# A change to a kernel

A Trainium2 kernel in raw Bass. Each change is traced through the code before it is run; then its result is given, and at the end why.

## The inputs

From the reference program:

~~~python
D_MODEL = 1024
BATCH = 1
SEQ = 256
DEPTH = 2
N_A_LAYERS = DEPTH // 2
N_B_LAYERS = DEPTH - N_A_LAYERS
D_FF = ((8 * D_MODEL // 3) + 127) // 128 * 128
CONV_WIDTH = 31
HEAD_DIM = 128
N_HEADS = D_MODEL // HEAD_DIM
MOBA_BLOCK = 256
MOBA_TOPK = 3
Q_CHUNK = 32
RMS_EPS = 1e-6
LN_EPS = 1e-5
MACARON_WEIGHT = 0.5
NEG_INF = -1e30
GRID_W = 64
NORM_EPS = 1e-6
NA_HEADS = 8
NA_HEAD_DIM = 64
NA_WIDTH = NA_HEADS * NA_HEAD_DIM
NA_KH_MAX = 8
NA_KW = 16
SSD_D_INNER = D_MODEL
SSD_HEAD_DIM = 64
SSD_HEADS = SSD_D_INNER // SSD_HEAD_DIM
SSD_GROUPS = 4
SSD_STATE = 128
SSD_CONV = 4
SSD_CHUNK = 128
SSD_CONV_DIM = SSD_D_INNER + 2 * SSD_GROUPS * SSD_STATE
DT_MIN = 0.001
DT_MAX = 0.1
EVEN_SPLITS = [NA_WIDTH, 2 * NA_WIDTH, 3 * NA_WIDTH,
               3 * NA_WIDTH + SSD_D_INNER,
               3 * NA_WIDTH + SSD_D_INNER + SSD_CONV_DIM]
EVEN_IN_WIDTH = 3 * NA_WIDTH + SSD_D_INNER + SSD_CONV_DIM + 2 * SSD_HEADS
EVEN_MIX_WIDTH = NA_WIDTH + SSD_D_INNER
def setup_inputs(seed=0):
    out = dict(first_inputs(seed))
    for name, value in second_inputs(seed + 1).items():
        if name != "x":
            out[name + "_2"] = value
    return out
def setup_inputs(seed=0):
    import zlib
    import numpy as np
    out = dict(_drawn_inputs(seed))
    spreads = {}
    factors = {'ffn_norm_post': 3.133,
     'kv_norm': 3.862,
     'even_mix_norm_2': 4.556,
     'na_q_norm_2': 8.0,
     'na_k_norm_2': 8.0,
     'na_rel_bias_2': 8.0,
     'ssd_conv_b_2': 8.0,
     'ssd_D_2': 200.0,
     'ssd_out_norm_2': 6.736,
     'odd_mix_norm_2': 8.0,
     'gqa_q_norm_2': 8.0,
     'gqa_k_norm_2': 8.0,
     'ffn_norm_2': 5.234}
    for name, (base, spread) in spreads.items():
        noise = np.random.default_rng([zlib.crc32(name.encode()), seed]).standard_normal(out[name].shape)
        drawn = base * np.exp(spread * noise) if base else spread * noise
        out[name] = __import__('jax').numpy.asarray(drawn.astype(out[name].dtype))
    for name, factor in factors.items():
        out[name] = (out[name] * factor).astype(out[name].dtype)
    return out
~~~

## The kernel

This version passes the check below. Parts that the changes do not touch are left out, as marked.

~~~python
from contextlib import ExitStack
import numpy as np
import concourse.bass as bass
from concourse import mybir
F32 = mybir.dt.float32
F32R = mybir.dt.float32r
ACT = mybir.ActivationFunctionType
ALU = mybir.AluOpType
AX = mybir.AxisListType
D = 1024
FF = 2816
NJ = FF // 256
# ... lines 13 to 17 left out
WINDOW = 160
NF = WINDOW // 2
BIG = 1.0e33
NEG = -1.0e30
GAINS = (["pre00", "post00", "mixpre0", "mixpost0", "pre01", "post01", "pre10", "post10",
# ... lines 23 to 35 left out
DFT = {"main": 0, "tail": WINDOW, "taps": 2 * WINDOW, "back": 3 * WINDOW}
N_DFT = 3 * WINDOW + 256
def fourier():
    w = 2 * np.pi * (np.arange(NF) + 0.5) / WINDOW
# ... lines 40 to 47 left out
    c[0:NF, DFT["back"]:] = np.concatenate([np.cos(a), -np.sin(a)], axis=1) * 2 / WINDOW
# ... lines 49 to 124 left out
def pack_rows(i):
    a, b = i["ffn_norm_pre"], i["ffn_norm_post"]
    v = {"pre00": a[0, 0], "post00": b[0, 0], "pre01": a[0, 1], "post01": b[0, 1],
         "pre10": a[1, 0], "post10": b[1, 0], "pre11": a[1, 1], "post11": b[1, 1],
         "mixpre0": i["mix_norm_pre"][0], "mixpre1": i["mix_norm_pre"][1],
# ... lines 130 to 142 left out
    wdt = i["even_w_in_2"][0][:, 4608:4640].reshape(8, 128, 32).transpose(1, 0, 2).reshape(128, 256)
    return np.concatenate([tiles(i["ssd_conv_w_2"][0], 16),
                           tiles(i["ssd_conv_b_2"], 16), wdt,
                           tiles(i["conv_ln_g"], 8), tiles(i["conv_ln_b"], 8)], axis=1)
def pack_bias(i):
    return np.concatenate([i["conv_b_in"][0].reshape(2, 4, 256).transpose(1, 0, 2).ravel(), i["conv_b_out"][0],
                           i["conv_b_dw"][0]])[None]
STAGES = ("a", "conv", "b", "c", "attn", "d", "even", "e", "odd", "f")
PIECES = {"a": 33, "conv": 12, "b": 33, "c": 33, "attn": 16, "d": 33, "even": 24, "e": 33, "odd": 10, "f": 33}
FIRST = {s: sum(PIECES[q] for q in STAGES[:n]) for n, s in enumerate(STAGES)}
N_PIECES = sum(PIECES.values())
ENTRY = {"a": "pre00", "conv": "mixpre0", "b": "pre01", "c": "pre10", "attn": "kv", "d": "pre11", "even": "evenmix",
         "e": "ffn0", "odd": "oddmix", "f": "ffn1"}
AFTER = {s: ENTRY[q] for s, q in zip(STAGES, STAGES[1:])}
POST = {"a": "post00", "conv": "mixpost0", "b": "post01", "c": "post10", "attn": "mixpost1", "d": "post11"}
HALF = ("a", "b", "c", "d")
LATE = {ENTRY[s] for s in "abcdef"}
def ffn_cols(f, j):
    return FIRST[f] + (3 * j - 1 if j else 0)
def ffn_rows(f, j):
    return FIRST[f] + (3 * j + 4 if j < NJ - 1 else 32)
def pair_bank(j, t):
# ... lines 165 to 170 stand in the diff
    def __init__(self, sem):
        self.sem, self.n, self.at = sem, 0, {}
    def __call__(self, *step, by=1):
        self.n += by
        assert self.at.setdefault(step, self.n) == self.n, step
        return self.sem, by
class Silent:
    def __getattr__(self, name):
        return self
    def __call__(self, *a, **k):
        return self
class Waits:
    def __init__(self, engine):
        self.engine, self.seen = engine, {}
    def wait_ge(self, steps, *step):
        if isinstance(self.engine, Silent):
            return
        n = steps.at[step]
        if self.seen.get(steps, 0) < n:
            self.engine.wait_ge(steps.sem, n)
            self.seen[steps] = n
class Room:
    pass
def spread(ap, at, n):
    dims = [list(d) for d in ap.ap]
    return bass.AP(tensor=ap.tensor, offset=ap.offset, ap=dims[:at] + [[0, n]] + dims[at:])
def build(nc, x_in, w_in, rows_in, small_in, cols_in, bias_in, taps_in, rpb_in, cst_in, out):
    ctx = ExitStack()
    with ctx:
# ... lines 200 to 206 left out
        def bank(b, n=1):
            return ps[:, 512 * b:512 * (b + n)]
# ... lines 209 to 249 left out
        with ExitStack() as early:
            cv = Room()
            cv.bhl = sb("bhl", [128, 4096], F32R, early)
            cv.W = sb("spectra", [NF, 3, D], F32, early)
# ... lines 254 to 262 left out
            with ExitStack() as ph:
# ... lines 264 to 266 left out
                cv.y = sb("cy", [NF, 2, 2, 256], F32, ph)
                cv.y2 = sb("cy2", [NF, 2, 2, 256], F32, ph)
                cv.yh = sb("cyh", [NF, 2, 2, 256], F32R, ph)
                cv.yl = sb("cyl", [NF, 2, 2, 256], F32R, ph)
# ... lines 271 to 344 left out
        squared, act_hi, silu, hT_hi = steps("squared"), steps("act_hi"), steps("silu"), steps("hT_hi")
        kept, exped, copied = steps("kept"), steps("exped"), steps("copied")
        act_lo, hT_lo, scaled, added, product = steps("act_lo"), steps("hT_lo"), steps("scaled"), steps("added"), steps("product")
# ... lines 348 to 408 left out
            def fill(self, most, done):
                while most and self.room(done):
                    self.need(self.next + 1)
                    most -= 1
# ... lines 413 to 416 left out
        def tensor_program(pe, on):
# ... lines 418 to 432 left out
            def project(name, p, t, b, emptied_by, act=(xTh, xTl), bias=None, mid=None):
                on.wait_ge(act_lo, name, t, 1)
                clear(b)
                emptied[b] = [emptied_by]
                if bias is not None:
                    mm(bank(b), ones2[:, :], bias, True, False)
                for half in range(2):
                    if p + half < HALVED:
                        on.wait_ge(lo, p + half, "half")
                    else:
                        on.wait_ge(*split_of(p + half))
                    H, L = hi_part(p + half, 4), lo_part(p + half, 4)
                    for k in range(4):
                        kk = 4 * half + k
                        if k == 2 and p + half < HALVED:
                            on.wait_ge(lo, p + half)
                        m = mm3(bank(b), act[0][:, kk, t, :], act[1][:, kk, t, :], H[:, k, :], L[:, k, :],
                                kk == 0 and bias is None, kk == 7)
                    if t == 1:
                        m.then_inc(*multiplied(p + half))
                    elif half == 1:
                        m.then_inc(*projected(p))
                    if half == 0 and mid:
                        mid()
            def project_t(name, p, act, b0, emptied_by, mid=None):
                on.wait_ge(act_lo, name, 0, 1)
                on.wait_ge(act_lo, name, 1, 1)
# ... lines 460 to 479 left out
            def down(stage, p, t, lhs, first, last, emptied_by, mid=None):
                on.wait_ge(*split_of(p))
                if first:
                    clear(2 * t, 2 * t + 1)
                H, L = hi_part(p, 2), lo_part(p, 2)
                for k in range(2):
                    if k and mid:
                        mid()
                    for half in range(2):
                        u = slice(512 * half, 512 * half + 512)
                        m = mm3(bank(2 * t + half), lhs(k)[0], lhs(k)[1], H[:, k, u], L[:, k, u],
                                first and k == 0, last and k == 1)
# ... lines 492 to 497 left out
            def turn_in(name, t):
                on.wait_ge(ident_in)
                on.wait_ge(scaled, name, t)
                for b in range(2):
                    clear(6 + b)
                    transposes(6 + b, [xn[:, t, 512 * b + 128 * k:512 * b + 128 * k + 128] for k in range(4)]).then_inc(*flipped(name, t, b))
                    emptied[6 + b] = [(act_lo, name, t, b)]
            def post_step(stage, t):
                return (product, "post", stage, t) if stage in POST else (added, stage, t)
            def ffn(f, beside=None):
                r, name = rooms[f], ENTRY[f]
                def gate(j, t, mid=None):
                    project(name, ffn_cols(f, j), t, ffn_bank(j, t), (product, f, j, t), mid=mid)
                def turn(j, ts):
                    b = turn_bank(j, ts[0])
                    clear(b)
                    for t in ts:
                        on.wait_ge(product, f, j, t)
# ... lines 516 to 532 left out
                for j in range(2, NJ - 1):
# ... lines 534 to 538 left out
                    if beside:
                        beside(j)
                j = NJ - 1
                for t in range(2):
                    gate(j, t)
                    dn(j - 1, t, lambda: turn(j, (t,)))
                    if t == 1 and f in AFTER:
                        turn_in(AFTER[f], 0)
                    dn(j, t)
            def spectrum(j):
                n = j - 4
                if 0 <= n < 4:
                    part, u = spectrum_of(n)
                    b = 7 - j % 2
                    clear(b)
                    on.wait_ge(made, "dft")
                    on.wait_ge(made, "taps")
                    h, l = (table(p, "taps", NF, NF * part) for p in (cv.dfh, cv.dfl))
                    mm3(bank(b)[0:NF, :], h, l, cv.th[:, u], cv.tl[:, u], True, True).then_inc(*formed("taps", n))
                    emptied[b] = [(copied, "spectra", n)]
            def conv():
                p0 = FIRST["conv"]
                on.wait_ge(made, "ones2")
# ... lines 562 to 568 stand in the diff
                    clear(b)
                    for kt in range(w + 1):
                        on.wait_ge(act_lo, "u", j, kt)
                    for part in range(2):
                        o = bank(b)[0:NF, 256 * part:256 * part + 256]
                        for kt in range(w + 1):
                            h, l = (table(p, "main" if kt == w else "tail", NF, NF * part) for p in (cv.dfh, cv.dfl))
                            m = mm3(o, h, l, cv.uh[:, j % 2, kt, :], cv.ul[:, j % 2, kt, :], kt == 0, kt == w)
                    m.then_inc(*formed("window", j, w))
                    emptied[b] = [(product, "crossed", j, w)]
                def back(j, w):
                    b = 2 + j % 2
                    clear(b)
                    o = bank(b)[:, 256 * w:256 * w + 256]
                    on.wait_ge(act_lo, "y", j, w)
                    mm(o, ones2[:, :], cv.bhl[:, 3072 + 256 * j:3328 + 256 * j], True, False)
                    for part in range(2):
                        h, l = (table(p, "back", 128, 128 * part)[0:NF, :] for p in (cv.dfh, cv.dfl))
                        m = mm3(o, h, l, cv.yh[:, w, part, :], cv.yl[:, w, part, :], False, part == 1)
                    m.then_inc(*formed("conv", j, w))
                    if j >= 2 or w:
                        emptied[b] = [(copied, "ya", j, w)]
                def both(j):
                    forward(j, 0)
                    forward(j, 1)
                glu(0, 0)
                glu(1, 0, lambda: turn_in("mixpre0", 1))
                glu(0, 1, lambda: forward(0, 0))
                glu(1, 1, lambda: forward(0, 1))
# ... lines 598 to 623 stand in the diff
                        if q % 2 == 0:
                            on.wait_ge(act_lo, "convout", t, q // 2)
                        if q == 3 and t == 1:
                            turn_in("pre01", 0)
                        if t == 0 and q == 1:
                            back(3, 1)
                        if t == 0 and q == 3:
                            begin(1)
                        on.wait_ge(*split_of(p))
                        H, L = hi_part(p, 2), lo_part(p, 2)
                        for k in range(2):
                            kk = 2 * q + k
                            for h in range(2):
                                m = mm3(bank(2 * t + h), xTh[:, kk, t, :], xTl[:, kk, t, :], H[:, k, 512 * h:512 * h + 512],
                                        L[:, k, 512 * h:512 * h + 512], False, kk == 7)
                        if t == 1:
                            m.then_inc(*multiplied(p))
                        elif q == 3:
                            m.then_inc(*tail("conv"))
                    emptied[2 * t] = emptied[2 * t + 1] = [post_step("conv", t)]
            def attn():
                p0 = FIRST["attn"]
                r = rooms["attn"]
                def v_part(j, t, mid=None):
                    project("kv", p0 + 2 * j, t, pair_bank(j, t), (copied, "vv", j, t), mid=mid)
# ... lines 649 to 673 left out
                def values(i):
# ... lines 675 to 685 left out
                    emptied[b] = [(act_lo, "omoba", i)]
                def out(q, t):
                    on.wait_ge(act_lo, "omoba", q)
# ... lines 689 to 718 left out
            def even():
                p0 = FIRST["even"]
                def z_part(j, t, mid=None):
                    project("evenmix", p0 + 2 * j, t, pair_bank(j, t), (silu, "z", j, t), mid=mid)
# ... lines 723 to 737 left out
                def state_products(t):
                    on.wait_ge(silu, "xc", 3)
# ... lines 740 to 746 left out
                def qk_part(j, t):
                    project("evenmix", p0 + 12 + 2 * j, t, 6 + t, (made, "qk", j, t))
# ... lines 749 to 753 left out
                def x_turn(b):
                    on.wait_ge(silu, "xc", 5 + 2 * b)
# ... lines 756 to 759 left out
                def decays(u):
# ... lines 761 to 763 left out
                    for r in range(2):
                        clear(2 + r)
                        mm(bank(2 + r), ev.trir[:, 0, :], spread(ev.trir[:, 1 + r, :], 1, 4), True, False)
# ... lines 767 to 769 left out
                    for r in range(2):
                        g = 64 * r + 32 * l
                        mm(bank(2 + r), ev.trir[g:g + 32, 4, :], spread(ev.selr[g:g + 32, 4 * q:4 * q + 4], 2, 128), False, True).then_inc(*formed("decay", u, r))
# ... lines 773 to 787 left out
                def crossing(l):
# ... lines 789 to 795 left out
                    emptied[0] = emptied[1] = [(product, "off", l)]
                def v_part(t):
                    project("evenmix", p0 + 16, t, 6 + t, (copied, "vn", t))
                def turn_ssd(l):
                    on.wait_ge(made, "ssd_out", l)
                    b0 = 2 if l else 6
                    for b in range(2):
                        clear(b0 + b)
                        transposes(b0 + b, [xn[:, l, 512 * b + 128 * k:512 * b + 128 * k + 128] for k in range(4)]).then_inc(*flipped("ssd", l, b))
                        emptied[b0 + b] = [(act_lo, "ssd", l, b)]
                def scores(i):
# ... lines 807 to 809 left out
                    for hh in range(2):
                        mm(bank(6 + hh), ev.trir[:, 0, :], spread(ev.winr[:, :], 1, 8), True, False)
# ... lines 812 to 827 left out
                def values(i):
# ... lines 829 to 835 left out
                    emptied[5] = [(act_lo, "ohood", i)]
                def out_ssd(q, t, mid=None):
                    on.wait_ge(act_lo, "ssd", t, 1)
                    down("even", p0 + 18 + q, t, lambda k: (xTh[:, 2 * q + k, t, :], xTl[:, 2 * q + k, t, :]), q == 0, False, None, mid)
                def out_hood(q, t):
                    on.wait_ge(act_lo, "ohood", 2 * q + 1)
# ... lines 842 to 848 left out
                on.wait_ge(act_lo, "evenmix", 1, 1)
# ... lines 850 to 926 left out
            def odd():
                p0 = FIRST["odd"]
                r = rooms["odd"]
                def kv_part(t):
                    project("oddmix", p0, t, 2 * t, (copied, "vg", t))
                def q_part(t, mid=None):
                    project("oddmix", p0 + 2, t, 1 + 2 * t, (roped, "qg", 0, t), mid=mid)
# ... lines 934 to 978 left out
                def values(i):
# ... lines 980 to 987 left out
                    emptied[b] = [(act_lo, "ogqa", i)]
                def out(i, t):
                    p, k = p0 + 6 + i // 2, i % 2
                    on.wait_ge(act_lo, "ogqa", i)
# ... lines 992 to 1064 left out
            conv()
# ... lines 1066 to 1073 left out
        def xn_free(stage, t):
            return {"conv": (act_lo, "convout", t, 1), "attn": (flipped, "mixpre1", t, 1), "even": (flipped, "ssd", t, 1)}.get(
# ... lines 1076 to 1085 left out
        def input_free(stage):
            return {"conv": (multiplied, FIRST["conv"] + 11), "attn": (multiplied, FIRST["attn"] + 15),
                    "even": (multiplied, FIRST["even"] + 23), "odd": (multiplied, FIRST["odd"] + 9)}.get(
                stage, (multiplied, ffn_cols(stage, NJ - 1) + 1) if stage in rooms else None)
        def scalar_program(act, on):
# ... lines 1091 to 1135 left out
            def tables(j):
# ... lines 1137 to 1147 left out
                if 0 <= n < 4:
                    part, u = spectrum_of(n)
                    src = bank(7 - j % 2)[0:NF, :]
                    on.wait_ge(formed, "taps", n)
                    if part:
                        act.activation(cv.W[:, 1, u], src, ACT.Copy, scale=-1.0)
                    act.activation(cv.W[:, 2 * part, u], src, ACT.Copy).then_inc(*copied("spectra", n))
            def ffn(f, free, beside=None):
                r, name, p0 = rooms[f], ENTRY[f], FIRST[f]
                def gate(j, t):
# ... lines 1158 to 1161 left out
                    act.activation(r.sg[:, j % 2, t, :], bank(ffn_bank(j, t))[:, 0:256], ACT.Silu, scale=stat(("r", name, t))).then_inc(*silu(f, j, t))
                def turn(j, ts):
# ... lines 1164 to 1168 left out
                    src = bank(b).rearrange("p (f t n) -> p f t n", f=2, t=2)[:, :, u, :]
                    act.activation(r.hTh[:, j % 2, :, u, :], src, ACT.Copy).then_inc(*hT_hi(f, j, ts[0]))
# ... lines 1171 to 1183 left out
                for j in range(2, NJ - 1):
# ... lines 1185 to 1189 left out
                    ring.need(p + 3)
                    turn(j, (0, 1))
                    ring.fill(1, p + 3)
                    if beside:
                        beside(j)
                j = NJ - 1
                ring.need(p0 + 33)
                gate(j, 0)
                turn(j, (0,))
                ring.fill(1, p0 + 29)
                seam(f, 0, p0 + 29)
                gate(j, 1)
                ring.fill(1, p0 + 31)
                turn(j, (1,))
                if f in AFTER:
                    turn_in(AFTER[f], 0, free=input_free(f))
                ring.fill(1, p0 + 31)
                seam(f, 1, p0 + 32)
            def conv():
                p0 = FIRST["conv"]
                def glu(j, t):
# ... lines 1211 to 1217 stand in the diff
                        on.wait_ge(formed, "window", j - 2, 1)
                    act.activation(cv.uh[:, j % 2, t, :], cv.u[:, j % 2, t, :], ACT.Copy).then_inc(*act_hi("u", j, t))
                def y_hi(j, w):
                    on.wait_ge(made, "y", j, w)
                    if j:
                        on.wait_ge(formed, "conv", j - 1, w)
                    act.activation(cv.yh[:, w, :, :], cv.y[:, w, :, :], ACT.Copy).then_inc(*act_hi("y", j, w))
                def keep(j):
                    on.wait_ge(formed, "conv", j, 1)
                    act.activation(cv.ya[:, :, 256 * j:256 * j + 256], halves(2 + j % 2, 2), ACT.Copy).then_inc(*copied("ya", j, 1))
                def keep_half(j, w):
                    on.wait_ge(formed, "conv", j, w)
                    act.activation(cv.ya[:, w, 256 * j:256 * j + 256], bank(2 + j % 2)[:, 256 * w:256 * w + 256], ACT.Copy).then_inc(*copied("ya", j, w))
                def begin(t, b):
                    u = xn[:, t, 512 * b:512 * b + 512].rearrange("p (k n) -> p k n", k=4)
                    on.wait_ge(cols_in_)
                    on.wait_ge(flipped, "convout", t, b)
                    on.wait_ge(flipped, "mixpre0", t, 1)
                    for k in range(4):
                        c = 4 * b + k
                        g, a = COLS["lng"][0] + c, COLS["lnb"][0] + c
                        s = act.activation(u[:, k, :], bank(6 + b)[:, 128 * k:128 * k + 128], ACT.Silu, bias=cols[:, a:a + 1], scale=cols[:, g:g + 1])
                    s.then_inc(*silu("conv", t, b))
                    on.wait_ge(silu, "conv", t, b)
                    on.wait_ge(multiplied, p0 + 7)
                    act.activation(xTh[:, 4 * b:4 * b + 4, t, :], u, ACT.Copy).then_inc(*act_hi("convout", t, b))
                ring.need(p0 + 2)
                glu(0, 0)
                ring.fill(2, p0)
                ring.need(p0 + 4)
                turn_in("mixpre0", 1, free=input_free("a"))
                u_hi(0, 0)
                glu(1, 0)
                u_hi(1, 0)
                ring.fill(2, p0)
                y_hi(0, 0)
                glu(0, 1)
                u_hi(0, 1)
                ring.fill(2, p0 + 2)
                glu(1, 1)
                y_hi(0, 1)
                u_hi(1, 1)
                ring.fill(2, p0 + 4)
                ring.need(p0 + 8)
                glu(2, 0)
                u_hi(2, 0)
                keep(0)
# ... lines 1265 to 1284 stand in the diff
                y_hi(3, 1)
                begin(0, 1)
                keep_half(3, 1)
                ring.need(p0 + 12)
                ring.fill(1, p0 + 8)
                begin(1, 0)
                begin(1, 1)
                seam("conv", 0, p0 + 8)
                ring.fill(1, p0 + 9)
                ring.fill(1, p0 + 10)
                turn_in("pre01", 0, free=(multiplied, p0 + 10))
                ring.fill(1, p0 + 11)
                seam("conv", 1, p0 + 12)
            def attn():
                p0 = FIRST["attn"]
                r = rooms["attn"]
                def v_part(j, t):
                    on.wait_ge(*filled(p0 + 2 * j, t))
                    act.activation(at.vv[:, t, 512 * j:512 * j + 512], bank(pair_bank(j, t)), ACT.Copy).then_inc(*copied("vv", j, t))
                def heads(what, p, dst, j, b0, n, scale):
                    h = 4 * j + 2 * n
                    on.wait_ge(*(projected, p) if n == 0 else used(p))
# ... lines 1307 to 1376 left out
            def head_stat(dst, src, n, *name):
                act.activation(dst, src.rearrange("p (h d) -> p h d", d=64), ACT.Square).then_inc(*squared(*name))
            def even():
# ... lines 1380 to 1383 left out
                def z_part(j, t):
                    on.wait_ge(*filled(p0 + 2 * j, t))
                    act.activation(ev.zs[:, t, 512 * j:512 * j + 512], bank(pair_bank(j, t)), ACT.Silu).then_inc(*silu("z", j, t))
# ... lines 1387 to 1409 left out
                def gate(i, n):
                    ch = 4 * GROUPS[i] + 2 * n
                    on.wait_ge(convolved, "xp", i, n)
                    act.activation(ev.xc[:, ch:ch + 2, :], ev.xc[:, ch:ch + 2, :], ACT.Silu).then_inc(*silu("xc", 2 * i + n))
# ... lines 1414 to 1491 left out
                on.wait_ge(act_lo, "evenmix", 0, 1)
# ... lines 1493 to 1701 left out
            conv()
            ffn("b", (multiplied, FIRST["conv"] + 11))
# ... lines 1704 to 1710 left out
        def vector_program(dve, on):
# ... lines 1712 to 1742 left out
            def post_scale(stage, t):
# ... lines 1744 to 1753 left out
                STT(tmp[:, :], bank(2 * t, 2), stat(("r", "post", stage, t)), gain(POST[stage]), ALU.mult, ALU.mult).then_inc(*product("post", stage, t))
                on.wait_ge(product, "post", stage, t)
                TT(x[:, t, :], x[:, t, :], tmp[:, :], ALU.add).then_inc(*added(stage, t))
            def turn_in(name, t, dst=(xTh, xTl)):
                for b in range(2):
                    on.wait_ge(act_hi, name, t, b)
                    u = slice(4 * b, 4 * b + 4)
                    TT(dst[1][:, u, t, :], halves(6 + b), dst[0][:, u, t, :].bitcast(F32), ALU.subtract).then_inc(*act_lo(name, t, b))
# ... lines 1762 to 1785 left out
            def ffn(f, beside=None):
                r, name, p0 = rooms[f], ENTRY[f], FIRST[f]
                def gate(j, t):
                    on.wait_ge(silu, f, j, t)
                    STT(r.hb[:, j % 2, t, :], bank(ffn_bank(j, t))[:, 256:512], stat(("r", name, t)), r.sg[:, j % 2, t, :], ALU.mult, ALU.mult).then_inc(*product(f, j, t))
                def turn(j, ts):
                    u = slice(ts[0], ts[-1] + 1)
                    src = bank(turn_bank(j, ts[0])).rearrange("p (f t n) -> p f t n", f=2, t=2)[:, :, u, :]
                    on.wait_ge(hT_hi, f, j, ts[0])
                    TT(r.hTl[:, j % 2, :, u, :], src, r.hTh[:, j % 2, :, u, :].bitcast(F32), ALU.subtract).then_inc(*hT_lo(f, j, ts[0]))
# ... lines 1796 to 1808 left out
                for j in range(2, NJ - 1):
# ... lines 1810 to 1817 left out
                    if beside:
                        beside(j)
                j = NJ - 1
                ring.need(p0 + 33)
                gate(j, 0)
                turn(j, (0,))
                ring.fill(1, p0 + 29)
                post_scale(f, 0)
                late = f in AFTER and AFTER[f] in LATE
                if late:
                    pre_scale(AFTER[f], f, 0)
                gate(j, 1)
                if f in AFTER and not late:
                    pre_scale(AFTER[f], f, 0)
                turn(j, (1,))
                ring.fill(1, p0 + 31)
                if f in AFTER:
                    turn_in(AFTER[f], 0)
                ring.fill(1, p0 + 31)
                seam(f, 1, p0 + 32)
            def conv():
                p0 = FIRST["conv"]
# ... lines 1840 to 1846 stand in the diff
                def straight(j, w):
                    u = slice(256 * j, 256 * j + 256)
                    on.wait_ge(formed, "window", j, w)
                    on.wait_ge(copied, "spectra", 3)
                    TT(cv.y[:, w, :, :], bank(6 + w)[0:NF, :].rearrange("p (a n) -> p a n", a=2), spread(cv.W[:, 0, u], 1, 2), ALU.mult).then_inc(*product("straight", j, w))
                def across(j, w):
                    src = bank(6 + w)[0:NF, :]
                    crossed = bass.AP(tensor=src.tensor, offset=src.offset + 256, ap=[list(src.ap[0]), [-256, 2], [1, 256]])
                    TT(cv.y2[:, w, :, :], crossed, cv.W[:, 1:3, 256 * j:256 * j + 256], ALU.mult).then_inc(*product("crossed", j, w))
                    on.wait_ge(product, "crossed", j, w)
                    TT(cv.y[:, w, :, :], cv.y[:, w, :, :], cv.y2[:, w, :, :], ALU.add).then_inc(*made("y", j, w))
                def filtered(j, w):
                    straight(j, w)
                    across(j, w)
                def y_lo(j, w):
                    on.wait_ge(act_hi, "y", j, w)
                    TT(cv.yl[:, w, :, :], cv.y[:, w, :, :], cv.yh[:, w, :, :].bitcast(F32), ALU.subtract).then_inc(*act_lo("y", j, w))
                def moments(j, ts=(0, 1)):
                    for t in ts:
                        on.wait_ge(copied, "ya", j, t if j >= 2 else 1)
                        bs = stat(("bn", t), 24)
                        dve.bn_stats(bs[:, 6 * j:6 * j + 6], cv.ya[:, t, 256 * j:256 * j + 256]).then_inc(*made("bn", t, j))
                def deviation(t):
                    on.wait_ge(made, "bn", t, 3)
                    dve.bn_aggr(stat(("mv", t), 2), stat(("bn", t), 24)).then_inc(*made("mv", t))
                def normal(t):
                    on.wait_ge(made, "mv", t)
                    on.wait_ge(rstd, "ln", t)
                    for b in range(2):
                        u = cv.ya[:, t, 512 * b:512 * b + 512]
                        TS(u, u, stat(("mv", t), 2)[:, 0:1], stat(("r", "ln", t)), ALU.subtract, ALU.mult).then_inc(*kept("ya", t, b))
                def begin(t, b):
                    u = xn[:, t, 512 * b:512 * b + 512].rearrange("p (k n) -> p k n", k=4)
                    on.wait_ge(act_hi, "convout", t, b)
                    v = slice(4 * b, 4 * b + 4)
                    TT(xTl[:, v, t, :], u, xTh[:, v, t, :].bitcast(F32), ALU.subtract).then_inc(*act_lo("convout", t, b))
                ring.need(p0 + 2)
                glu(0, 0)
                ring.fill(2, p0)
                ring.need(p0 + 4)
                turn_in("mixpre0", 1)
                u_lo(0, 0)
                glu(1, 0)
                u_lo(1, 0)
                ring.fill(2, p0)
                filtered(0, 0)
                glu(0, 1)
                y_lo(0, 0)
                u_lo(0, 1)
                ring.fill(2, p0 + 2)
                filtered(0, 1)
                glu(1, 1)
                y_lo(0, 1)
                u_lo(1, 1)
                ring.fill(2, p0 + 4)
                ring.need(p0 + 8)
                filtered(1, 0)
                filtered(1, 1)
                glu(2, 0)
# ... lines 1906 to 1938 stand in the diff
                normal(1)
                ring.fill(1, p0 + 8)
                begin(1, 0)
                begin(1, 1)
                seam("conv", 0, p0 + 8)
                ring.fill(1, p0 + 9)
                turn_in("pre01", 0)
                ring.fill(1, p0 + 10)
                ring.fill(1, p0 + 11)
                seam("conv", 1, p0 + 12)
            def attn():
                p0 = FIRST["attn"]
                r = rooms["attn"]
                def scores(i):
                    on.wait_ge(scored, "moba", i)
                    on.wait_ge(const_in["dm"])
                    if i >= 3:
                        on.wait_ge(turned, "moba", i - 3, 1)
                    for t in range(2):
                        n, a = 128 * (t + 1), 12 * (i % 3) + 6 * t
                        P = r.sc[:, i % 3, t, :, 0:n]
                        S = bank(2 * i, 2).rearrange("p (h t n) -> p h t n", h=2, t=2)[:, :, t, 0:n]
# ... lines 1961 to 1975 left out
                def values(i):
                    on.wait_ge(act_hi, "omoba", i)
                    d = slice(2 * i, 2 * i + 2)
                    TT(xTl[:, d, :, :], bank(moba_out(i)).rearrange("p (h t n) -> p h t n", h=2, t=2), xTh[:, d, :, :].bitcast(F32), ALU.subtract).then_inc(*act_lo("omoba", i))
# ... lines 1980 to 2021 left out
            def head_scale(dst, src, n, *name):
                on.wait_ge(rstd, *name)
                TT(dst, src.rearrange("p (h d) -> p h d", d=64), spread(stat(("r", *name), n), 2, 64), ALU.mult).then_inc(*made(*name))
            def even():
# ... lines 2026 to 2043 left out
                def steps_begin():
# ... lines 2045 to 2047 left out
                    TT(d3[0], bank(3)[:, 0:64].rearrange("p (t n) -> p t n", t=2), spread(db, 1, 2), ALU.add).then_inc(*made("dt"))
# ... lines 2049 to 2058 left out
                def steps_end():
# ... lines 2060 to 2066 left out
                    STT(d3[1], d3[0], -1.0, spread(d[7][:, 0:32], 1, 2), ALU.mult, ALU.mult).then_inc(*made("a"))
                    on.wait_ge(made, "a")
                    on.wait_ge(copied, "masks")
                    dve.tensor_copy(a2.rearrange("p (m u h) -> p m u h", u=2, h=16),
                                    spread(d[1].rearrange("p (m h) -> p m h", h=16), 2, 2)).then_inc(*made("a2"))
                def sums():
# ... lines 2073 to 2082 left out
                    TT(ev.rows[:, :, :], spread(ev.act[:, 2, :], 1, 16), spread(ev.sel[:, 0:16], 2, 128), ALU.mult).then_inc(*made("rows"))
# ... lines 2084 to 2088 left out
                def qk_scale(j, t):
                    dst = heads(ev.qn[:, t, :])
                    on.wait_ge(rstd, "qk", j, t)
                    v = TT(dst, heads(bank(6 + t)), spread(stat(("r", "qk", j, t), 8), 2, 64), ALU.mult)
                    v.then_inc(*made("qk", j, t))
                    if j == 0:
                        on.wait_ge(made, "gqk")
                        on.wait_ge(made, "qk", j, t)
                        TT(dst, dst, spread(ev.gqk[:, :], 1, 8), ALU.mult).then_inc(*made("qkg", j, t))
# ... lines 2098 to 2101 left out
                def entering(l):
                    on.wait_ge(copied, "xs", 1 - l, 1)
                    on.wait_ge(made, "dte")
                    TT(xe_of(l).rearrange("p (h d) -> p h d", d=64), heads(xn[:, 1 - l, :]), spread(ev.dte[:, l, :], 2, 64), ALU.mult).then_inc(*made("xe", l))
                def steps_x(u):
# ... lines 2107 to 2110 left out
                    for r in range(2):
                        v = TT(heads(ev.xd[:, u % 2, r, :]), heads(xn[:, l, 256 * q:256 * q + 256]),
                               spread(d3[0][:, l, 16 * r + 4 * q:16 * r + 4 * q + 4], 2, 64), ALU.mult)
                    v.then_inc(*made("xd", u))
                def weigh(u):
                    l, q = u // 4, u % 4
                    on.wait_ge(copied, "cb", 1)
                    for r in range(2):
                        on.wait_ge(exped, "decay", u, r)
                        TT(M_of(u, r), M_of(u, r), spread(ev.cb[:, l, q, 128 * l:128 * l + 128], 1, 4), ALU.mult).then_inc(*weighed("ssd", u, r))
                def crossed(l):
# ... lines 2122 to 2124 left out
                    TT(heads(tmp[:, :]), heads(bank(0, 2)), spread(ev.dec[:, 1 - l, :], 2, 64), ALU.mult).then_inc(*product("off", l))
                def skipped(l):
# ... lines 2127 to 2129 left out
                    TT(heads(xn[:, l, :]), heads(xn[:, l, :]), spread(Dk, 2, 64), ALU.mult).then_inc(*made("xk", l))
                    on.wait_ge(made, "xk", l)
                    on.wait_ge(product, "off", l)
                    TT(xn[:, l, :], xn[:, l, :], tmp[:, :], ALU.add).then_inc(*made("ssd_skip", l))
                def gated(l):
# ... lines 2135 to 2139 left out
                    on.wait_ge(silu, "z", 1, l)
# ... lines 2141 to 2150 left out
                def turn_ssd(l):
                    for b in range(2):
                        on.wait_ge(act_hi, "ssd", l, b)
                        u = slice(4 * b, 4 * b + 4)
                        TT(xTl[:, u, l, :], halves((2 if l else 6) + b), xTh[:, u, l, :].bitcast(F32), ALU.subtract).then_inc(*act_lo("ssd", l, b))
# ... lines 2156 to 2183 left out
                def values(i):
                    on.wait_ge(act_hi, "ohood", i)
                    TT(ev.oTl[:, i, :, :], bank(5)[:, 0:256].rearrange("p (t n) -> p t n", t=2), ev.oTh[:, i, :, :].bitcast(F32), ALU.subtract).then_inc(*act_lo("ohood", i))
# ... lines 2187 to 2287 left out
            def odd():
                p0 = FIRST["odd"]
                r = rooms["odd"]
                def tables_of_gains():
                    on.wait_ge(const_in["cs"])
                    on.wait_ge(small_in_)
                    on.wait_ge(act_lo, "oddmix", 0, 1)
                    for m, name in enumerate(("gq", "gk")):
                        g64 = small[:, SMALL[name][0]:SMALL[name][0] + 64]
                        turned64 = bass.AP(tensor=g64.tensor, offset=g64.offset + 1, ap=[list(g64.ap[0]), [0, 2], [2, 32], [-1, 2]])
                        TT(od.gcs[:, m, 0, :, :], od.cs[:, 0, :, :], spread(g64, 1, 2), ALU.mult)
# ... lines 2299 to 2302 left out
                def rope(m, src, n, t, dst, *name):
                    a, b = (r_[:, 0:64 * n].rearrange("p (h d) -> p h d", d=64) for r_ in (od.r1, od.r2))
                    sw = bass.AP(tensor=src.tensor, offset=src.offset + 1, ap=[list(src.ap[0]), [64, n], [2, 32], [-1, 2]])
# ... lines 2306 to 2309 left out
                    TT(b.rearrange("p h (m u) -> p h m u", u=2), sw, spread(od.gcs[:, m, 1, t, :].rearrange("p (m u) -> p m u", u=2), 1, n), ALU.mult)
                    TT(a, src, spread(od.gcs[:, m, 0, t, :], 1, n), ALU.mult).then_inc(*made("rope", *name))
# ... lines 2312 to 2348 left out
                def values(i):
                    on.wait_ge(act_hi, "ogqa", i)
                    TT(xTl[:, i, :, :], bank(gqa_out(i))[:, 0:256].rearrange("p (t n) -> p t n", t=2), xTh[:, i, :, :].bitcast(F32), ALU.subtract).then_inc(*act_lo("ogqa", i))
# ... lines 2352 to 2402 left out
            conv()
# ... lines 2404 to 2411 left out
        def gpsimd_program(pool, on):
# ... lines 2413 to 2431 left out
            def conv():
# ... lines 2433 to 2435 left out
                seam("conv")
            def even():
                on.wait_ge(act_lo, "evenmix", 0, 1)
# ... lines 2439 to 2474 left out
            conv()
# ... lines 2476 to 2482 left out
        def sync_program(sp, on):
# ... lines 2484 to 2494 left out
            def gain_used(name):
                post = {g: s for s, g in POST.items()}
                return (product, "post", post[name], 1) if name in post else (made, "ssd_out", 1) if name == "ssdnorm" else (scaled, name, 1)
            def load_gains(first, last):
                for i in range(first, last + 1):
                    if i >= NGAIN:
                        on.wait_ge(*gain_used(GAINS[i - NGAIN]))
                    sp.dma_start(gains[:, i % NGAIN, :], spread(rows_in[i, :], 0, 128)).then_inc(*gain_in[i % NGAIN](GAINS[i], by=16))
# ... lines 2503 to 2505 left out
            def nab_load(i):
# ... lines 2507 to 2514 left out
                for r in range(4):
                    for j in range(4):
                        off = 2 * i * 465 + (j - r + 7) * 31 - 48
                        src = bass.AP(tensor=rpb_in.tensor, offset=off, ap=[[1, 64], [465, 2], [1, 64]])
                        sp.dma_start(dst[64 * (r % 2):64 * (r % 2) + 64, r // 2, :, 64 * j:64 * j + 64], src).then_inc(*nab_in[i](i, by=16) if (r, j) == (3, 3) else nab_in[i](i, r, j, by=16))
# ... lines 2520 to 2523 left out
            sp.dma_start(small[:, :], spread(small_in[0, :], 0, 128)).then_inc(*small_in_(by=16))
# ... lines 2525 to 2529 left out
            sp.dma_start(cv.brow[:, :], spread(bias_in[0, 3072:4096], 0, 2)).then_inc(*bias_in_[2](by=16))
            on.wait_ge(squared, "pre00", 1)
            sp.dma_start(tmp[0:2, :], spread(bias_in[0, 2048:3072], 0, 2)).then_inc(*bias_in_[1](by=16))
            fetch(10)
            on.wait_ge(flipped, "pre00", 1, 1)
            sp.dma_start(xn[0:2, :, :], spread(bias_in[0, 0:2048], 0, 2).rearrange("p (t n) -> p t n", t=2)).then_inc(*bias_in_[0](by=16))
# ... lines 2536 to 2543 left out
            on.wait_ge(act_lo, "kv", 0, 1)
# ... lines 2545 to 2551 left out
            on.wait_ge(act_lo, "evenmix", 0, 1)
# ... lines 2553 to 2564 left out
            on.wait_ge(act_lo, "oddmix", 0, 1)
# ... lines 2566 to 2606 left out
~~~

## The check

Each version is built for the chip and then run in the instruction-level simulator with its race detector on. The run must end, and the outputs must be finite and agree with the reference within bounds. A version can fail by a data race, a semaphore race, a deadlock, NaN or inf, wrong values, a read of memory that it has not written, or a refusal by the build. The simulator fills memory that was never written with NaN and refuses most reads of bytes that still belong to an earlier tile.

## Change 1, to the kernel above

~~~diff
--- before.py
+++ after.py
@@ -165,6 +165,8 @@
     return 4 * (1 - t) + j
 def ffn_bank(j, t):
     return (2 + j if t else 4 + j) if j < 2 else 4 + t
+def conv_bank(j, t):
+    return ffn_bank(j, t) if j < 2 else 2 + j
 def turn_bank(j, t):
     return 6 + (j + t) % 2
 class Steps:
@@ -562,7 +564,7 @@
                 on.wait_ge(made, "bias", 7)
                 on.wait_ge(made, "dft")
                 def glu(j, t, mid=None):
-                    project("mixpre0", p0 + 2 * j, t, ffn_bank(j, t), (product, "conv", j, t),
+                    project("mixpre0", p0 + 2 * j, t, conv_bank(j, t), (product, "conv", j, t),
                             bias=cv.bhl[:, 512 * j:512 * j + 512], mid=mid)
                 def forward(j, w):
                     b, first = 6 + w, True
@@ -598,26 +600,28 @@
                 glu(2, 0, lambda: both(1))
                 back(0, 0)
                 back(0, 1)
-                glu(2, 1)
+                glu(3, 0, lambda: forward(2, 0))
                 back(1, 0)
                 back(1, 1)
-                forward(2, 0)
-                glu(3, 0, lambda: forward(2, 1))
+                glu(2, 1, lambda: forward(3, 0))
                 back(2, 0)
-                glu(3, 1, lambda: forward(3, 0))
+                def middle():
+                    forward(2, 1)
+                    back(3, 0)
+                glu(3, 1, middle)
                 back(2, 1)
-                back(3, 0)
-                forward(3, 1)
-                def begin(t):
+                def begin(t, beside=None):
                     for b in range(2):
                         on.wait_ge(kept, "ya", t, b)
                         clear(6 + b)
                         transposes(6 + b, [cv.ya[:, t, 512 * b + 128 * k:512 * b + 128 * k + 128] for k in range(4)]).then_inc(*flipped("convout", t, b))
                         emptied[6 + b] = [(silu, "conv", t, b)]
+                    if beside:
+                        beside()
                     clear(2 * t, 2 * t + 1)
                     for h in range(2):
                         mm(bank(2 * t + h), ones2[:, :], cv.bhl[:, 2048 + 512 * h:2560 + 512 * h], True, False)
-                begin(0)
+                begin(0, lambda: forward(3, 1))
                 for t in range(2):
                     for q in range(4):
                         p = p0 + 8 + q
@@ -1211,7 +1215,7 @@
                     on.wait_ge(*filled(p0 + 2 * j, t))
                     if j >= 2:
                         on.wait_ge(act_lo, "u", j - 2, t)
-                    act.activation(cv.u[:, j % 2, t, :], bank(ffn_bank(j, t))[:, 256:512], ACT.Sigmoid).then_inc(*silu("glu", j, t))
+                    act.activation(cv.u[:, j % 2, t, :], bank(conv_bank(j, t))[:, 256:512], ACT.Sigmoid).then_inc(*silu("glu", j, t))
                 def u_hi(j, t):
                     on.wait_ge(product, "conv", j, t)
                     if j >= 2:
@@ -1265,20 +1269,21 @@
                 y_hi(1, 0)
                 y_hi(1, 1)
                 ring.fill(1, p0 + 4)
+                glu(3, 0)
+                y_hi(2, 0)
+                u_hi(3, 0)
+                keep(1)
+                ring.fill(1, p0 + 5)
                 glu(2, 1)
+                keep_half(2, 0)
                 u_hi(2, 1)
-                keep(1)
-                y_hi(2, 0)
-                ring.fill(2, p0 + 6)
-                glu(3, 0)
-                u_hi(3, 0)
+                y_hi(3, 0)
+                ring.fill(1, p0 + 6)
+                keep_half(3, 0)
                 y_hi(2, 1)
-                keep_half(2, 0)
-                y_hi(3, 0)
                 glu(3, 1)
+                u_hi(3, 1)
                 keep_half(2, 1)
-                u_hi(3, 1)
-                keep_half(3, 0)
                 on.wait_ge(pooled, "mhalf")
                 act.activation(stat("table"), mhalf[:, 0:1], ACT.Silu)
                 begin(0, 0)
@@ -1840,7 +1845,7 @@
                 def glu(j, t):
                     on.wait_ge(silu, "glu", j, t)
                     u = cv.u[:, j % 2, t, :]
-                    TT(u, u, bank(ffn_bank(j, t))[:, 0:256], ALU.mult).then_inc(*product("conv", j, t))
+                    TT(u, u, bank(conv_bank(j, t))[:, 0:256], ALU.mult).then_inc(*product("conv", j, t))
                 def u_lo(j, t):
                     on.wait_ge(act_hi, "u", j, t)
                     TT(cv.ul[:, j % 2, t, :], cv.u[:, j % 2, t, :], cv.uh[:, j % 2, t, :].bitcast(F32), ALU.subtract).then_inc(*act_lo("u", j, t))
@@ -1906,33 +1911,33 @@
                 u_lo(2, 0)
                 y_lo(1, 0)
                 y_lo(1, 1)
+                ring.fill(1, p0 + 4)
+                filtered(2, 0)
                 moments(0)
-                ring.fill(1, p0 + 4)
+                glu(3, 0)
+                y_lo(2, 0)
+                u_lo(3, 0)
+                moments(1)
+                filtered(3, 0)
+                ring.fill(1, p0 + 5)
                 glu(2, 1)
                 u_lo(2, 1)
-                moments(1)
-                filtered(2, 0)
-                y_lo(2, 0)
-                ring.fill(1, p0 + 6)
+                y_lo(3, 0)
+                moments(2, (0,))
                 filtered(2, 1)
-                glu(3, 0)
-                u_lo(3, 0)
-                y_lo(2, 1)
-                ring.fill(1, p0 + 6)
-                moments(2, (0,))
-                filtered(3, 0)
-                y_lo(3, 0)
-                glu(3, 1)
-                moments(2, (1,))
-                u_lo(3, 1)
                 moments(3, (0,))
                 deviation(0)
+                y_lo(2, 1)
+                glu(3, 1)
                 normal(0)
+                u_lo(3, 1)
+                moments(2, (1,))
+                begin(0, 0)
                 straight(3, 1)
                 across(3, 1)
-                begin(0, 0)
                 y_lo(3, 1)
                 begin(0, 1)
+                ring.fill(1, p0 + 6)
                 moments(3, (1,))
                 deviation(1)
                 ring.need(p0 + 12)
~~~

### Trace

1. Hunks in order.
   - `conv_bank(j, t)` is new: (0,0)→4, (0,1)→2, (1,0)→5, (1,1)→3, j=2→4, j=3→5.
   - Tensor `glu` uses it.
   - The tensor order moves glu(3,0) ahead of glu(2,1), shifts the forwards and backs, and puts forward(3,1) inside `begin(0, ...)` after its transposes (banks 6 and 7).
   - Scalar `glu` reads the new bank, and the scalar order of `y_hi`, `keep`, `keep_half` and `ring.fill` changes.
   - Vector `glu` reads the new bank, and the vector order of `filtered`, `moments`, `y_lo` and `begin` changes.

2. Projection banks. The tensor order of projections is (0,0) b4, (1,0) b5, (0,1) b2, (1,1) b3, (2,0) b4, (3,0) b5, (2,1) b4, (3,1) b5. `project` does `clear(b)` and then sets `emptied[b] = [emptied_by]`. So (2,1) is held by `(product, "conv", 2, 0)` and (3,1) by `(product, "conv", 3, 0)`. Both readers, the Sigmoid and the TT, use `conv_bank` too. Scalar reads columns 256:512 first, and the vector waits `silu, "glu", j, t` before reading the same bank. The banks agree on all three engines.

3. Weight pieces. glu(3,0) now needs p0+6 and p0+7 before p0+4 and p0+5 are released. Can they be resident together? Both scalar and vector keep `ring.need(p0 + 8)` before glu(2,0), so they are already required there. Increments of `multiplied` still run p0+4, p0+5, p0+6, p0+7, because only t=1 posts them. The new `ring.fill(1, p0 + 5)` stands before glu(2,1) on both engines. At most it should ask for p0+4 to be multiplied, which glu(2,1) posts after its first half and before `mid()`. The body of `room` is left out, but nothing printed makes this a cycle.

4. First trips of the new order. In glu(3,0), forward(2,0) needs `act_lo "u",2,0`, printed before `filtered(2,0)` on vector, and bank 6 free by `product "crossed",1,0`, also earlier. Vector filtered(2,0) then gets window (2,0). Scalar glu(3,0) needs `filled` for piece p0+6, posted by the same projection. Scalar y_hi(2,0) waits `formed "conv",1,0`, and back(1,0) follows glu(3,0) with y_lo(1,0) already issued. These close.

5. Middle trip. forward(3,0) inside glu(2,1) needs `act_lo "u",3,0`. Vector u_lo(3,0) precedes filtered(3,0), and bank 6 was emptied by crossed(2,0). Scalar u_hi(3,0) waits window (1,1), done in `both(1)`. back(2,0) on bank 2 waits `copied "ya",0,1` from keep(0), and needs y_lo(2,0), which is issued. y_hi(3,0) waits `formed "conv",2,0`, which follows glu(2,1) on the tensor queue. No loop arises.

6. glu(3,1) runs `middle`: forward(2,1) on bank 7 needs u(2,1) and crossed(1,1). back(3,0) on bank 3 needs `copied "ya",1,1` from keep(1) and y_lo(3,0). Vector issues y_lo(3,0) before moments(2,(0,)) and filtered(2,1). Scalar keep_half(3,0) then receives conv(3,0), which feeds moments(3,(0,)), deviation(0) and, with the left-out "ln" rstd, normal(0). back(2,1) waits `copied "ya",2,0` and y_lo(2,1), which vector issues before glu(3,1). These also close.

7. Now the last trip, `begin(0, lambda: forward(3, 1))`. The tensor loop for b=0,1 waits `kept "ya",0,b`, transposes into banks 6 and 7, and records
   `emptied[6 + b] = [(silu, "conv", t, b)]`.
   After b=1, bank 7 carries `(silu, "conv", 0, 1)`. Only then does `beside()` run forward(3,1), whose first lines are `b, first = 6 + w, True` and `clear(b)`, with b = 7. So before any window product the tensor queue waits for `silu("conv", 0, 1)`. The body of `clear` is left out; its use throughout, with `emptied` set beside it, is to wait on that entry.

8. Who posts `silu("conv", 0, 1)`? Scalar `begin(0, 1)`, whose last Silu activation reads `bank(6 + b)` = bank 7. What comes before it on that queue? The scalar hunk ends at `begin(0, 0)`, and the unchanged lines that follow are `y_hi(3, 1)` and then `begin(0, 1)`. The Trainium skill's PSUM page calls the ScalarE queue strict FIFO, so begin(0,1) cannot overtake the wait of y_hi(3,1).

9. y_hi(3,1) does `on.wait_ge(made, "y", 3, 1)`. That step is posted by the last TT of vector `across(3, 1)`, after `straight(3, 1)`, which waits `formed, "window", 3, 1`. That is posted only by `m.then_inc(*formed("window", j, w))` at the end of forward(3,1), the block held in step 7.

10. Could a different count meet one of these waits? `Steps` gives each named step its own running value, and `wait_ge` uses `steps.at[step]`. silu("conv",0,1) is a later value than silu("conv",0,0), and no other printed scalar block between them posts `silu`. `made "y",3,1` likewise has one poster. Could `seen` skip the tensor wait? Nothing before it on the tensor queue needs a silu value that late.

11. Was the old order free of this? There forward(3,1) stood before begin(0), so bank 7 was held by crossed(2,1), and the b=1 transpose waited crossed(3,1). Scalar's y_hi(3,1) then begin(0,1) fitted that order. The new tensor order needs begin(0,1) ahead of y_hi(3,1), and the scalar lines were not swapped. Vector also has straight(3,1) before begin(0,1), but since silu("conv",0,1) comes from scalar alone, the cycle lies in the scalar order.

12. Does the machine reach that point? Scalar begin(0,0) waits flipped(convout,0,0) and multiplied p0+7, both posted before forward(3,1). Vector begin(0,0) then gets its act_hi and moves to straight(3,1). All three queues stop there: tensor on silu(conv,0,1), scalar on made(y,3,1), vector on formed(window,3,1).

13. Weighing. The bank remap and the earlier reorderings hold on the printed lines. The cycle tensor clear(7) → scalar begin(0,1) → scalar y_hi(3,1) → vector across(3,1) → tensor forward(3,1) depends on no timing. Only a `clear` that did not wait would avoid it, and that would leave bank 7 overwritten under the scalar read. The forecast is a hang in the conv stage.

Verdict before the run: it deadlocks (chance of passing: 3 in 100).

### Result

The version failed with a data race.

~~~text
RaceCondition: Single-core race (core 0)
WRITE(cy) without proper synchronization with prior op READ(cy) which is DVE instruction #148, but this WRITE is only synchronized with DVE instructions through #147.
Prior Instruction I-10514 : DVE TensorTensor wait:S[s_act_hi]>=16 out=[dt.float32r@cyl_set:[[1024, 80], [1, 512]]] in=[dt.float32@cy_set:[[1024, 80], [1, 512]], dt.float32@cyh_set:[[1024, 80], [1, 512]]] op=AluOpType.subtract  update:S[s_act_lo]++1
Current Instruction I-10518 : DVE TensorTensor wait:S[s_formed]>=11 out=[dt.float32@cy_set:[[1024, 80], [1, 512]]] in=[dt.float32@ps_set+3072:[[4096, 80], [1, 512]], dt.float32@spectra_set+512:[[3072, 80], [0, 2], [1, 256]]] op=AluOpType.mult  update:S[s_product]++1
~~~

## Trying a fix

The message names two DVE accesses to the w = 0 half of `cy`. Prior #148 is a `y_lo`: it reads `cy` and `cyh` and writes `cyl`. The current write reads `ps_set+3072`, bank 6, and `spectra_set+512`, so it is `straight(2, 0)`; #148 is then `y_lo(1, 0)`. Formerly forward(2,0) followed back(1,0), whose wait on `act_lo, "y", 1, 0` covered that read. The change puts forward(2,0) inside `glu(3, 0, lambda: forward(2, 0))`, before back(1,0). The latest Vector step it waits for is u_lo(2,0), issued just before `y_lo(1, 0)`. `straight` must itself wait for the previous j's `y_lo`. For w = 1 and for j = 3 the u_lo waits already cover it. The deadlock of steps 7 to 9 also stands, so scalar `begin(0, 1)` must precede `y_hi(3, 1)`.

~~~diff
--- before.py
+++ after.py
@@ -1288,6 +1288,6 @@
                 act.activation(stat("table"), mhalf[:, 0:1], ACT.Silu)
                 begin(0, 0)
+                begin(0, 1)
                 y_hi(3, 1)
-                begin(0, 1)
                 keep_half(3, 1)
                 ring.need(p0 + 12)
@@ -1851,4 +1851,6 @@
                     TT(cv.ul[:, j % 2, t, :], cv.u[:, j % 2, t, :], cv.uh[:, j % 2, t, :].bitcast(F32), ALU.subtract).then_inc(*act_lo("u", j, t))
                 def straight(j, w):
+                    if j:
+                        on.wait_ge(act_lo, "y", j - 1, w)
                     u = slice(256 * j, 256 * j + 256)
                     on.wait_ge(formed, "window", j, w)
~~~

The added wait names an increment that the vector queue has already issued, so it orders the read before the write and cannot block for ever. With the scalar swap, `silu("conv", 0, 1)` depends only on the transposes and `multiplied` p0+7, so forward(3,1) can start; `y_hi(3, 1)` then follows it. Back(3,1) comes later still on the tensor queue. The remaining risk lies in the left-out ring code and the moved `fill` calls, and in an ordering that the first race hid. Chance of passing: 82 in 100.

The patched version passed the check.

The run passed with both edits, so the wait in `straight` cures the race; no chip ran the patched version. The swap was not tested alone, so "The deadlock of steps 7 to 9 also stands" is likely, not proven: the body of `clear` is left out. "depends only on the transposes" is too narrow: `begin` also waits `cols_in_` and `flipped, "mixpre0", t, 1`. Scalar `y_hi(3, 1)` now runs behind `begin(0, 1)`.

## Why change 1 failed

The rule comes from the message: in this check a Vector write must be ordered by a wait or an explicit drain, directly or through other queues, behind an earlier Vector read of the same bytes. Before the change `on.wait_ge(act_lo, "y", j, w)` in `back` gave that order.

The second fault, likely by the printed lines, has its own rule: an in-order queue must not put the release of a bank behind a wait that needs that bank.

On a chip harm looks unlikely. The Trainium skill gives VectorE a strict FIFO and has the next op normally wait for the pipe to empty, and `y_lo(1, 1)` stands between the two. The skill's measured same-engine hazard is read-after-write; this pair is write-after-read.

The trace in hindsight. Step 4 missed the fault. It says "Vector filtered(2,0) then gets window (2,0)" and that the waits close, and as a statement about blocking that holds. It checked who frees bank 6 but never who still reads `cv.y[:, 0]`, the buffer `straight` overwrites. The diff prints both the move of `forward(2, 0)` and, on Vector, `u_lo(2, 0)` before `y_lo(1, 0)`, so the gap could be read beforehand.

Step 13's "the earlier reorderings hold" is false, because the move of `forward(2, 0)` opened this race. Its forecast of a hang was not what the run showed, because the race at j=2 stopped the version before the j=3 place.

The cycle of steps 7 to 12 was therefore never run. By the printed lines it is likely real. The patched version lacks it: scalar `begin(0, 1)` stands before `y_hi(3, 1)`, so `silu("conv", 0, 1)` no longer waits behind `made, "y", 3, 1`.

To carry over. When a change moves a matmul block ahead of another on the tensor queue, list the waits of the block it overtakes, and for each reused SBUF buffer check that the next writer's waits still cover the last read, even on the same engine.
